# A change to a kernel

A Trainium2 kernel in Tile. Each change is traced through the code before it is run; then its result is given, and at the end why.

## The inputs

From the reference program:

~~~python
D_MODEL = 1024
BATCH = 1
SEQ = 1024
DEPTH = 1
HG_HEADS = 8
HG_DK = 128
HG_DV = D_MODEL // HG_HEADS
HG_KW = HG_HEADS * HG_DK
HG_VW = HG_HEADS * HG_DV
HG_CHUNK = 64
NSA_HEADS = 16
NSA_KV_HEADS = 4
NSA_GROUP = NSA_HEADS // NSA_KV_HEADS
NSA_DIM = 64
NSA_QW = NSA_HEADS * NSA_DIM
NSA_KVW = NSA_KV_HEADS * NSA_DIM
CMP_LEN = 32
CMP_STRIDE = 16
CMP_HIDDEN = 256
SEL_BLOCK = 64
SEL_TOPN = 8
SEL_FORCE = 1000.0
WINDOW = 512
NSA_Q_BLOCK = 32
ROPE_THETA = 10000.0
D_FF = ((8 * D_MODEL + 3 * 256 - 1) // (3 * 256)) * 256
DN_ALPHA = (2.0 * DEPTH) ** 0.25
DN_BETA = (8.0 * DEPTH) ** -0.25
LN_EPS = 1e-5
RMS_EPS = 1e-6
IN_SIZES = (HG_KW, HG_KW, HG_VW, HG_VW,
            NSA_QW, NSA_KVW, NSA_KVW, NSA_KVW, NSA_KVW, NSA_KVW, NSA_KVW,
            3 * NSA_HEADS, D_MODEL, D_MODEL)
IN_SPLITS = tuple(int(v) for v in np.cumsum(IN_SIZES)[:-1])
N_IN = int(sum(IN_SIZES))
kernel_name = 'hybrid_hgrn2_nsa_deepnorm_block'
_first_inputs = setup_inputs
~~~

The reference program's inputs, by name, type and shape:

~~~text
x: float32 [1, 1024, 1024]
positions: int32 [1, 1024]
w_in: float32 [1, 1024, 8752]
hg_lb_logits: float32 [2, 1024]
hg_norm_g: float32 [1, 128]
cmp_k_pos: float32 [1, 32, 64]
cmp_k_w1: float32 [1, 2048, 256]
cmp_k_b1: float32 [1, 256]
cmp_k_w2: float32 [1, 256, 64]
cmp_k_b2: float32 [1, 64]
cmp_v_pos: float32 [1, 32, 64]
cmp_v_w1: float32 [1, 2048, 256]
cmp_v_b1: float32 [1, 256]
cmp_v_w2: float32 [1, 256, 64]
cmp_v_b2: float32 [1, 64]
w_up_hg: float32 [1, 1024, 1024]
w_up_nsa: float32 [1, 1024, 1024]
w_o: float32 [1, 1024, 1024]
ln1_g: float32 [1, 1024]
ln1_b: float32 [1, 1024]
w_ffn_gate: float32 [1, 1024, 2816]
w_ffn_up: float32 [1, 1024, 2816]
w_ffn_down: float32 [1, 2816, 1024]
ln2_g: float32 [1, 1024]
ln2_b: float32 [1, 1024]
~~~

## The kernel

This version passes the check below. Parts that the changes do not touch are left out, as marked.

~~~python
import math
from contextlib import ExitStack, nullcontext
import numpy as np
import concourse.bass as bass
import concourse.tile as tile
from concourse import mybir
F32 = mybir.dt.float32
F32R = mybir.dt.float32r
I32 = mybir.dt.int32
AF = mybir.ActivationFunctionType
OP = mybir.AluOpType
AX = mybir.AxisListType
S = 1024
D = 1024
KT = D // 128
ST = S // 128
KV = 4
G = 4
HD = 64
HH = 8
FF = 2816
FT = FF // 128
ALPHA = 2.0 ** 0.25
NEG = -1e30
LN_EPS = 1e-5
# ... lines 26 to 31 stand in the diff
C_C0 = C_CM + 512
# ... lines 33 to 45 stand in the diff
    c[:, C_CB + 384:C_CB + 512] = tri
    c[:, C_WB:C_WB + 128] = np.where(j > i, np.float32(0), np.float32(NEG))
    c[:, C_WB + 512:C_WB + 640] = tri
    t = np.arange(8)[None, :, None] * 128 + np.arange(128)[:, None, None]
    n = np.arange(64)[None, None, :]
    ok = (16 * n + 31 <= t) & (n < 63)
    c[:, C_CM:C_CM + 512] = np.where(ok, np.float32(0), np.float32(NEG)).reshape(128, 512)
    c[:, C_C0:C_C0 + 64] = ok[:, 0].astype(np.float32)
    cur = t // 64
    k = np.arange(16)[None, None, :]
    forced = (k == 0) | (k == cur) | (k == cur - 1)
    fb = np.where(k <= cur, np.where(forced, np.float32(FORCE), np.float32(0)), np.float32(-1))
# ... lines 58 to 93 stand in the diff
    dbg = dbg or {}
    def copy(eng, o, i):
        if eng == "act":
            nc.scalar.copy(o, i)
        elif eng == "dve":
            nc.vector.tensor_copy(o, i)
        else:
            nc.gpsimd.tensor_copy(o, i)
# ... lines 102 to 104 left out
    def split(hi, lo, src, e1="act", e2="dve"):
        copy(e1, hi, src)
        sub(e2, lo, src, hi.bitcast(F32))
    def dma(o, i):
        o, i = (t.bitcast(F32) if t.dtype == F32R else t for t in (o, i))
        nc.sync.dma_start(o, i)
    def dmo(o, i):
        o, i = (t.bitcast(F32) if t.dtype == F32R else t for t in (o, i))
        nc.sync.dma_start(o, i)
    def mm3(ps, ah, al, bh, bl, start, stop):
        nc.tensor.matmul(ps, ah, bh, start=start, stop=False)
        nc.tensor.matmul(ps, ah, bl, start=False, stop=False)
        nc.tensor.matmul(ps, al, bh, start=False, stop=stop)
# ... lines 118 to 125 stand in the diff
        Rd = dram.tile([2, 2, 64, KV, 512], F32, name="Rd")
        Id = dram.tile([HH, 128, ST, 128], F32, name="Id")
        Gd = dram.tile([2, 8, 128, S], F32, name="Gd")
# ... lines 129 to 187 stand in the diff
            nc.vector.tensor_scalar(kk, kk, magic, None, op0=OP.subtract)
            rest = TWO_PI
# ... lines 190 to 195 left out
            lim = float(np.nextafter(np.float32(math.pi), np.float32(0)))
            nc.vector.tensor_scalar(ang, ang, lim, -lim, op0=OP.min, op1=OP.max)
            nc.scalar.activation(sinT, ang, AF.Sin)
            nc.scalar.activation(kk, ang, AF.Sin, scale=0.5)
# ... lines 200 to 212 stand in the diff
                    nc.vector.tensor_tensor(t[1], pb, sinT[:, sl], op=OP.mult)
                    nc.vector.tensor_tensor(t[2], pb, cosT[:, sl], op=OP.mult)
                    nc.gpsimd.tensor_tensor(t[0], t[0], t[1], op=OP.subtract)
# ... lines 216 to 222 stand in the diff
            def sink_q(kv):
                def f(half, y1, y2):
                    sl = slice(half * 512, half * 512 + 512)
                    for c, y in enumerate(halves(y1, y2)):
                        dmo(Qd[kv, 32 * c:32 * c + 32, :, sl].rearrange("d h s -> h d s"), y)
                return f
            def sink_k(br):
                def f(half, y1, y2):
                    sl = slice(half * 512, half * 512 + 512)
                    for c, y in enumerate(halves(y1, y2)):
                        r0 = 32 * (c % 2)
                        for rep in range(2):
                            dmo(Kd[br, :, c // 2, r0 + 64 * rep:r0 + 64 * rep + 32, sl], y)
                return f
            krt = [a0.tile([128, 2, 8, 64], F32, name=f"krt{j}", tag=f"krt{j}") for j in range(2)]
            def to_blocks(dst, half, src, eng):
                o = dst[:, :, :, half * 32:half * 32 + 32].rearrange("p a r m -> p m r a")
                i = src.rearrange("p (m r a) -> p m r a", r=8, a=2)
                for a in range(2):
                    if eng == "act":
                        nc.scalar.copy(o[:, :, :, a], i[:, :, :, a])
                    else:
                        nc.gpsimd.tensor_copy(o[:, :, :, a], i[:, :, :, a])
# ... lines 246 to 248 left out
            def compress_relay(kind):
                for j in range(2):
                    for a in range(2):
                        if kind == 0:
                            o = Rd[0, a, 32 * j:32 * j + 32].rearrange("d k x -> k d x")
                        else:
                            o = Rd[1, a, :, 2 * j:2 * j + 2].rearrange("d k x -> k d x")
                        dmo(o, krt[j][:, a].rearrange("p r m -> p (r m)"))
            def compress(kind, posT, w1, b1, w2, b2):
# ... lines 258 to 265 left out
                for a in range(2):
# ... lines 267 to 273 left out
                    kh = c0.tile([128, W + 8], F32R, name="kh")
                    kl = c0.tile([128, W + 8], F32R, name="kl")
                    split(kh, kl, kr)
                    def rhs(t, r):
                        o = r * 64 + a
                        return bass.AP(tensor=t.tensor, offset=t.offset + o,
                                       ap=[t.ap[0], [512, KV], [1, 64]])
                    for r4 in range(0, 8, 4):
                        w1r = c0.tile([128, 4, 256], F32, name="w1r")
                        nc.sync.dma_start(w1r, w1[:, 8 * a + r4:8 * a + r4 + 4])
                        w1h = c0.tile([128, 4, 256], F32R, name="w1h")
                        w1l = c0.tile([128, 4, 256], F32R, name="w1l")
                        split(w1h, w1l, w1r)
                        for r in range(4):
                            for j in range(2):
                                js = slice(j * 128, j * 128 + 128)
                                mm3(hps[j], w1h[:, r, js], w1l[:, r, js], rhs(kh, r4 + r), rhs(kl, r4 + r),
                                    a == 0 and r4 + r == 0, a == 1 and r4 + r == 7)
                hid = a0.tile([128, 2, KV * 64], F32, name="hid")
                for j in range(2):
                    sg = a0.tile([128, KV * 64], F32, name="sg")
# ... lines 295 to 298 left out
                if kind == 0:
# ... lines 300 to 302 left out
                    pk = ps0.tile([128, KV * 64], F32, name="hps0")
# ... lines 304 to 308 left out
                else:
                    b2r = a0.tile([1, 64], F32, name="b2r")
                    nc.sync.dma_start(b2r, b2.rearrange("d a -> a d"))
                    pv = ps0.tile([64, KV, 64], F32, name="hps0")
                    for kv in range(KV):
# ... lines 314 to 368 stand in the diff
                t = src
                nc.sync.dma_start(dbg[n], t if t.dtype == F32 else t.bitcast(F32))
# ... lines 371 to 384 stand in the diff
        lg = hc.tile([128, 2, HH], F32, name="lg")
        lt = hc.tile([128, 2, HH], F32, name="lt")
        ng = hc.tile([128, 1], F32, name="ng")
        nc.sync.dma_start(lg, lbl)
# ... lines 389 to 394 left out
        nc.vector.reciprocal(lt[:, 1], lt[:, 0])
        nc.vector.tensor_tensor(lb, lg[:, 0], lt[:, 1], op=OP.mult)
# ... lines 397 to 404 stand in the diff
        for j in range(2):
            a = hc.tile([128, 128], F32, name=f"at{j}")
            nc.vector.memset(a, 0.0)
            ats.append(a)
        def hgrn_head(h):
            vi = h1.tile([128, ST, 128], F32, name="vi")
            dma(vi, Id[h])
# ... lines 412 to 425 stand in the diff
                sg = h1.tile([128, 512], F32, name="sg", tag="sg")
                nc.scalar.activation(sg, p, AF.Tanh, scale=0.5)
                T["g", half] = h1.tile([128, 512], F32, name="g", bufs=2)
                nc.vector.scalar_tensor_tensor(T["g", half], sg, 1.0, p, op0=OP.add, op1=OP.mult)
            for half in range(2):
                f = T["f", half]
                nc.vector.tensor_scalar(f, f, lb1[:, h:h + 1], lbm[:, h:h + 1], op0=OP.mult, op1=OP.add)
# ... lines 433 to 439 stand in the diff
                nc.vector.tensor_scalar(f, f, -1.0, 1.0, op0=OP.mult, op1=OP.add)
                nc.vector.tensor_tensor_scan(b, cs[:, C_RS:C_RS + 512], b, 0.0, op0=OP.mult, op1=OP.add)
                eb = h1.tile([128, 512], F32, name="eb")
# ... lines 443 to 452 left out
                p = psp.tile([128, 512], F32, name="pj")
# ... lines 454 to 458 left out
                pot = psp.tile([128, 512], F32, name="pj")
                for pr in range(4):
# ... lines 461 to 463 left out
                    pa, pk, pkv0, pkv1 = (hps[:, 128 * j:128 * j + 128] for j in range(4))
# ... lines 465 to 473 left out
                    for e in range(2):
# ... lines 475 to 480 left out
                        sn = h1.tile([128, 128], F32, name="st", bufs=2)
                        nc.vector.scalar_tensor_tensor(sn, st, eb[:, t0 + 63:t0 + 64], pkv,
                                                       op0=OP.mult, op1=OP.add)
                        st = sn
                nc.scalar.copy(o, pot)
                nc.scalar.activation(o2, pot, AF.Square)
# ... lines 487 to 496 stand in the diff
                for j in range(4):
                    nc.tensor.transpose(p[:, j * 128:j * 128 + 128],
                                        rs[:, half * 4 + j:half * 4 + j + 1].to_broadcast([128, 128]), ident)
                o, g = T["o", half], T["g", half]
                nc.vector.scalar_tensor_tensor(o, o, ng, p, op0=OP.mult, op1=OP.mult)
                nc.gpsimd.tensor_tensor(o, o, g, op=OP.mult)
# ... lines 503 to 509 stand in the diff
                sg = h1.tile([128, 512], F32, name="sgo", tag="sg")
                nc.scalar.activation(sg, p, AF.Tanh, scale=0.5)
                dmo(Gd[which, i, :, half * 512:half * 512 + 512], sg)
        def load_kv(kv):
# ... lines 514 to 525 left out
        def unit(kv, qt, KV_):
            Q = t1.tile([128, G, 128], F32R, name="Q", bufs=2)
            dma(Q, Qd[kv, :, :, qt * 128:qt * 128 + 128])
            gt = lambda br: gates[:, qt, br * 16 + kv * 4:br * 16 + kv * 4 + 4]
            pc = t1.tile([128, G, 64], F32, name="pc", bufs=2)
            for g2 in range(2):
                ps = pss.tile([128, 512], F32, name="sc")
# ... lines 533 to 541 left out
            sm = t1.tile([128, 8, G], F32, name="sm", bufs=2)
# ... lines 543 to 578 left out
            def branch(br):
# ... lines 580 to 593 left out
                mx = t1.tile([128, G, 2], F32, name="mx", bufs=2)
                Ps = []
                for g in range(G):
                    P = t1.tile([128, S if br == 0 else 640], F32, name=f"P{br}", bufs=4)
                    for pi in range(npc):
                        ps = pss.tile([128, 512], F32, name="sc")
# ... lines 600 to 610 left out
                        else:
                            m = bb[:, :w // 64, None].to_broadcast([128, w // 64, 64])
                            po = po.rearrange("p (b s) -> p b s", s=64)
                            pi_ = pi_.rearrange("p (b s) -> p b s", s=64)
# ... lines 615 to 631 stand in the diff
                for g in range(G):
                    nc.tensor.transpose(pt[:n, g * 128:g * 128 + 128], src(g), ident)
                ph = t1.tile([128, 512], F32R, name="ph", bufs=2)
                pl = t1.tile([128, 512], F32R, name="pl", bufs=2)
# ... lines 636 to 638 left out
            pv = psv.tile([128, 512], F32, name="pv")
            Pw, kw0, nw = branch(1)
            Psl, _, ns = branch(0)
# ... lines 642 to 645 left out
            for j in range(ns):
                pv_tile(pv, lambda g: Psl[g][:, j * 128:j * 128 + 128], 128, KV_["v", 0][:, j],
                        False, j == ns - 1)
            ob = t1.tile([64, 512], F32, name="ob")
            nc.scalar.copy(ob, pv[64:128])
# ... lines 651 to 745 stand in the diff
                nc.vector.bn_stats(st6[:, j], y[:, j * 512:j * 512 + 512])
            mv = pool.tile([128, 2], F32, name="mv")
# ... lines 748 to 754 left out
        def out_projection(st, c, cc, W):
            half, j = st // 4, st % 4
            xr = n3.tile([128, 512], F32, name="xr", bufs=3)
            dma(xr, xS[st, :, cc])
            p = ps3.tile([128, 512], F32, name="p3")
# ... lines 760 to 763 left out
        def first_norm(st):
            half, j = st // 4, st % 4
            if j == 0:
                hT.append((mt if half else accp).tile([128, 2, KT, 512], F32R, name="mt"))
# ... lines 768 to 774 stand in the diff
                    k = c * 4 + q
                    nc.tensor.transpose(p[:, q * 128:q * 128 + 128], hn[:, k * 128:k * 128 + 128], ident)
# ... lines 777 to 800 stand in the diff
            return
        w4 = p2.enter_context(tc.tile_pool(name="w4", bufs=2))
        n4 = p2.enter_context(tc.tile_pool(name="n4", bufs=1))
        psg = p2.enter_context(tc.tile_pool(name="psg", bufs=2, space=bass.MemoryType.PSUM))
# ... lines 805 to 807 left out
        for f0 in range(0, FT, GS):
            fs = range(f0, min(f0 + GS, FT))
            act, wd = {}, {}
            for f in fs:
# ... lines 812 to 815 left out
                    h = w4.tile([128, KT, 128], F32R, name="wh", bufs=3)
                    l = w4.tile([128, KT, 128], F32R, name="wl", bufs=3)
# ... lines 818 to 824 left out
                for half in range(2):
                    pg = psg.tile([128, 512], F32, name="pg")
                    pu = psg.tile([128, 512], F32, name="pu")
# ... lines 828 to 841 left out
            for st in range(ST):
                ss = slice(st * 128, st * 128 + 128)
                for c in range(2):
                    cc = slice(c * 512, c * 512 + 512)
# ... lines 846 to 855 left out
def arrange(i):
# ... lines 857 to 860 left out
    def tiles(m, n):
        r, c = m.shape
        return f(m.reshape(r // 128, 128, c // n, n).transpose(2, 1, 0, 3))
    def pos_t(p):
        return f(p.reshape(2, 8, 2, 64).transpose(2, 3, 0, 1).reshape(128, 16))
    a = dict(
# ... lines 867 to 880 stand in the diff
        a[p + "b1"] = f(g(f"cmp_{p}_b1")[0].reshape(2, 128).T)
        w2 = g(f"cmp_{p}_w2")[0].reshape(2, 128, 64).transpose(1, 0, 2)
        a[p + "w2"] = f(np.concatenate([w2, w2], 2))
        a[p + "b2"] = f(g(f"cmp_{p}_b2").reshape(64, 1))
    a["wuh"] = tiles(g("w_up_hg")[0], 128)
    a["wun"] = tiles(g("w_up_nsa")[0], 128)
    a["wo"] = tiles(g("w_o")[0], 512)
    a["ln1"] = f(np.concatenate([g("ln1_g"), g("ln1_b")], 1))
    a["wfg"] = tiles(g("w_ffn_gate")[0], 128)
    a["wfu"] = tiles(g("w_ffn_up")[0], 128)
# ... lines 891 to 897 stand in the diff
    from concourse.bass_utils import run_bass_kernel_spmd
    arr = arrange(inputs)
    nc = bacc.Bacc("TRN2", target_bir_lowering=False, num_devices=1)
    arrays, args = {}, []
    for n in NAMES:
        arrays[f"in_{n}_dram"] = arr[n]
        args.append(nc.dram_tensor(f"in_{n}_dram", arr[n].shape, mybir.dt.from_np(arr[n].dtype),
                                   kind="ExternalInput").ap())
    args.append(nc.dram_tensor("out_0_dram", (1, S, D), F32, kind="ExternalOutput").ap())
# ... lines 907 to 910 left out
~~~

## The check

Each version is built for the chip and then run in the instruction-level simulator with its race detector on. The run must end, and the outputs must be finite and agree with the reference within bounds. A version can fail by a data race, a semaphore race, a deadlock, NaN or inf, wrong values, a read of memory that it has not written, or a refusal by the build. The simulator fills memory that was never written with NaN and refuses most reads of bytes that still belong to an earlier tile. Tile gives a tile its slot at its first write; tiles of one tag take their slots in the order in which the code first writes them, while other ready work may be reordered; a deadlock over slots is found when the kernel is built. The race detector takes semaphore waits and drains, with what follows from them, as order. Queue order serves between TensorE's matmuls and transposes, except in the row-tile case below; on another engine it does not order a compute instruction's write after an earlier compute instruction's read, whatever the distance. It also counts as data races, when nothing orders them, two engines on one PSUM bank and 32-partition quadrant, reads included; two matmuls from different row tiles of one tiling mode into one bank and quadrant; and two Pool instructions in which different Q7 cores both read or both write the same 16 partitions, the cores being counted from each operand's start partition. A wait on an engine's compute instruction covers its earlier compute instructions. Most reads of SBUF or PSUM bytes last written under another tensor's name are refused, padding included.

## Change 1, to the kernel above

~~~diff
--- before.py
+++ after.py
@@ -26,6 +26,7 @@
 RMS_EPS = 1e-6
 FORCE = 1000.0
 TWO_PI = 2.0 * math.pi
+A_ID, A_ON, A_IF, A_N = 0, 128, 192, 193
 C_CB = 0
 C_WB = C_CB + 512
 C_CM = C_WB + 640
@@ -33,13 +34,13 @@
 C_FB = C_C0 + 64
 C_RS = C_FB + 128
 C_HM = C_RS + 512
-C_ON = C_HM + 128
-C_IF = C_ON + 128
-C_N = C_IF + 2
-def constant_table():
-    full = np.zeros((128, 128 + C_N), np.float32)
-    full[:, :128] = np.eye(128, dtype=np.float32)
-    c = full[:, 128:]
+C_N = C_HM + 128
+def constant_tables():
+    a = np.zeros((128, A_N), np.float32)
+    a[:, :128] = np.eye(128, dtype=np.float32)
+    a[:, A_ON:A_ON + 64] = 1.0
+    a[:, A_IF] = np.tile((10000.0 ** (-np.arange(32) / 32)).astype(np.float32), 4)
+    c = np.zeros((128, C_N), np.float32)
     i = np.arange(128)[:, None]
     j = np.arange(128)[None, :]
     tri = np.where(j > i, np.float32(NEG), np.float32(0))
@@ -58,36 +59,33 @@
     c[:, C_FB:C_FB + 128] = fb.reshape(128, 128)
     c[:, C_RS:C_RS + 512] = (np.arange(512) % 64 != 0).astype(np.float32)
     c[:, C_HM:C_HM + 128] = ((i // 64 == j // 64) & (i <= j)).astype(np.float32)
-    c[:, C_ON:C_ON + 128] = 1.0
-    half = 32
-    inv = (10000.0 ** (-np.arange(half) / half)).astype(np.float32)
-    c[:, C_IF] = np.tile(inv, 4)
-    c[:, C_IF + 1] = RMS_EPS
-    return full
+    return a, c
 def rope_columns(width):
     c = np.arange(width).reshape(-1, 4, 2, 32)
     return c.transpose(0, 2, 1, 3).reshape(-1)
 OFF = dict(zip(
     ["hq", "hf", "hi", "hg", "nq", "kc", "vc", "ks", "vs", "kw", "vw", "ng", "ga", "gb"],
     np.cumsum([0, 1024, 1024, 1024, 1024, 1024, 256, 256, 256, 256, 256, 256, 48, 1024])))
-CHUNKS = {}
-def chunk_columns():
-    cols = []
+def column_order():
+    r = rope_columns(256)
+    pairs, names = [], []
     def add(name, idx):
-        idx = np.asarray(idx).reshape(-1, 128)
-        CHUNKS[name] = (len(cols), len(idx))
-        cols.extend(idx)
-    r = rope_columns(256)
+        for n, c in enumerate(np.asarray(idx).reshape(-1, 256)):
+            pairs.append(c)
+            names.append((name, n))
+    add("vc", OFF["vc"] + np.arange(256))
     add("kc", OFF["kc"] + r)
-    add("vc", OFF["vc"] + np.arange(256))
     add("ks", OFF["ks"] + r)
     add("kw", OFF["kw"] + r)
     add("nq", OFF["nq"] + rope_columns(1024))
-    for n in ("hq", "hf", "hg", "ga", "gb"):
-        add(n, OFF[n] + np.arange(1024))
-    return np.concatenate(cols)
-CHUNK_COLS = chunk_columns()
-def body(tc, xT, xS, pos, cst, wT, wV, wI, wG, lbl, normg, kpos, kw1, kb1, kw2, kb2, vpos, vw1, vb1,
+    add("vs", OFF["vs"] + np.arange(256))
+    add("vw", OFF["vw"] + np.arange(256))
+    add("hi", OFF["hi"] + np.arange(1024))
+    singles = np.concatenate([OFF[n] + np.arange(1024) for n in ("hq", "hf", "hg", "ga", "gb")])
+    return np.concatenate(pairs), {k: n for n, k in enumerate(names)}, singles
+PAIR_COLS, PAIRS, SINGLE_COLS = column_order()
+SINGLES = {n: 8 * j for j, n in enumerate(("hq", "hf", "hg", "ga", "gb"))}
+def body(tc, xT, xS, pos, csa, csb, wA, wB, wG, lbl, normg, kpos, kw1, kb1, kw2, kb2, vpos, vw1, vb1,
          vw2, vb2, wuh, wun, wo, ln1, wfg, wfu, wfd, ln2, out, dbg=None):
     nc = tc.nc
     ctx = ExitStack()
@@ -118,8 +116,11 @@
     with ctx:
         const = ctx.enter_context(tc.tile_pool(name="const", bufs=1))
         dram = ctx.enter_context(tc.tile_pool(name="dram", bufs=1, space=bass.MemoryType.DRAM))
-        ident = const.tile([128, 128], F32, name="ident")
-        nc.sync.dma_start(ident, cst[:, :128])
+        ca = const.tile([128, A_N], F32, name="ca")
+        nc.sync.dma_start(ca, csa)
+        ident = ca[:, A_ID:A_ID + 128]
+        powc = const.tile([128, 1], F32, name="powc")
+        nc.vector.memset(powc, -0.5)
         Qd = dram.tile([KV, 128, G, S], F32, name="Qd")
         Kd = dram.tile([2, KV, 2, 128, S], F32, name="Kd")
         Vd = dram.tile([8, 128, ST, 128], F32, name="Vd")
@@ -129,59 +130,64 @@
         Md = dram.tile([8, 128, S], F32, name="Md")
         Ad = dram.tile([8, 128, S], F32, name="Ad")
         Bd = dram.tile([KV, G, HD, S], F32, name="Bd")
-        px = ExitStack()
-        kc_ = px.enter_context(tc.tile_pool(name="kc_", bufs=1))
-        cs = kc_.tile([128, C_N], F32, name="cs")
-        nc.sync.dma_start(cs, cst[:, 128:])
-        xp = px.enter_context(tc.tile_pool(name="xp", bufs=1))
-        wp = px.enter_context(tc.tile_pool(name="wp", bufs=2))
-        xh = xp.tile([128, KT, S], F32R, name="xh")
-        xl = xp.tile([128, KT, S], F32R, name="xl")
-        def weights(src, n, tag=""):
-            w = wp.tile([128, KT, n], F32, name="w" + tag)
-            dma(w, src)
-            h = wp.tile([128, KT, n], F32R, name="wh" + tag)
-            l = wp.tile([128, KT, n], F32R, name="wl" + tag)
-            split(h, l, w)
-            return h, l
-        def proj_T(ps, w, half):
-            h, l = w
-            sl = slice(half * 512, half * 512 + 512)
-            for k in range(KT):
-                mm3(ps, h[:, k], l[:, k], xh[:, k, sl], xl[:, k, sl], k == 0, k == KT - 1)
-        def chunk(name, i):
-            base, n = CHUNKS[name]
-            assert i < n
-            return weights(wT[base + i], 128)
+        pk = ExitStack()
+        kc_ = pk.enter_context(tc.tile_pool(name="kc_", bufs=1))
         gates = kc_.tile([128, ST, 48], F32, name="gates")
         KC = kc_.tile([128, 2, KV * 64], F32R, name="KC")
         VC = kc_.tile([64, KV, 128], F32R, name="VC")
+        px = ExitStack()
+        xp = px.enter_context(tc.tile_pool(name="xp", bufs=1, side="right"))
+        xh = xp.tile([128, KT, S], F32R, name="xh")
+        xl = xp.tile([128, KT, S], F32R, name="xl")
+        def chunk(pool, src, n, e1="act", e2="dve"):
+            w = pool.tile([128, KT, n], F32, name="w")
+            dma(w, src)
+            h = pool.tile([128, KT, n], F32R, name="wh")
+            l = pool.tile([128, KT, n], F32R, name="wl")
+            split(h, l, w, e1, e2)
+            return h, l
+        def proj_T(ps, w, half, c0=0):
+            h, l = w
+            sl = slice(half * 512, half * 512 + 512)
+            cc = slice(c0, c0 + 128)
+            for k in range(KT):
+                mm3(ps, h[:, k, cc], l[:, k, cc], xh[:, k, sl], xl[:, k, sl], k == 0, k == KT - 1)
         p0 = ExitStack()
         with p0:
+            wpa = p0.enter_context(tc.tile_pool(name="wpa", bufs=2, side="right"))
             a0 = p0.enter_context(tc.tile_pool(name="a0", bufs=1))
             a2 = p0.enter_context(tc.tile_pool(name="a2", bufs=2))
             ps0 = p0.enter_context(tc.tile_pool(name="ps0", bufs=1, space=bass.MemoryType.PSUM))
+            def pair(name, i=0):
+                return chunk(wpa, wA[PAIRS[name, i]], 256)
+            w_first = pair("vc")
+            cosT = a0.tile([128, S], F32, name="cosT")
+            sinT = a0.tile([128, S], F32, name="sinT")
+            pt = a0.tile([128, S], I32, name="pt", tag="krt0")
+            dma(pt, pos.to_broadcast([128, S]))
+            x0x = ExitStack()
+            x0 = x0x.enter_context(tc.tile_pool(name="x0", bufs=1))
+            xr = []
+            for k in range(0, KT, 2):
+                r = x0.tile([128, 2, S], F32, name=f"xr{k}")
+                dma(r, xT[:, k:k + 2])
+                xr += [r[:, 0], r[:, 1]]
             wg = a0.tile([128, KT, 48], F32, name="wg")
-            nc.scalar.dma_start(wg, wG)
+            dma(wg, wG)
             gp = ps0.tile([128, ST, 48], F32, name="gp")
             for k in range(KT):
-                xr = a2.tile([128, S], F32, name="xr", tag="xr")
-                dma(xr, xT[:, k])
-                split(xh[:, k], xl[:, k], xr)
+                split(xh[:, k], xl[:, k], xr[k], "act", "pool" if k % 4 == 3 else "dve")
                 for st in range(ST):
-                    nc.tensor.matmul(gp[:, st], xr[:, st * 128:st * 128 + 128], wg[:, k],
+                    nc.tensor.matmul(gp[:, st], xr[k][:, st * 128:st * 128 + 128], wg[:, k],
                                      start=(k == 0 and st == 0), stop=(k == KT - 1),
                                      skip_group_check=True)
             nc.scalar.activation(gates, gp, AF.Tanh, scale=0.5)
             nc.vector.tensor_scalar(gates, gates, 0.5, 0.5, op0=OP.mult, op1=OP.add)
-            cosT = a0.tile([128, S], F32, name="cosT")
-            sinT = a0.tile([128, S], F32, name="sinT")
-            pt = a0.tile([128, S], I32, name="pt", tag="krt0")
-            nc.sync.dma_start(pt, pos.to_broadcast([128, S]))
+            x0x.close()
             ang = a0.tile([128, S], F32, name="ang", tag="krt1")
-            kk = a2.tile([128, S], F32, name="kk", tag="xr")
+            kk = a0.tile([128, S], F32, name="kk")
             nc.vector.tensor_copy(ang, pt)
-            nc.vector.tensor_scalar(ang, ang, cs[:, C_IF:C_IF + 1], None, op0=OP.mult)
+            nc.vector.tensor_scalar(ang, ang, ca[:, A_IF:A_IF + 1], None, op0=OP.mult)
             magic = 1.5 * 2.0 ** 23
             nc.vector.tensor_scalar(kk, ang, 1.0 / TWO_PI, None, op0=OP.mult)
             nc.vector.tensor_scalar(kk, kk, magic, None, op0=OP.add)
@@ -200,13 +206,13 @@
             nc.vector.tensor_tensor(kk, kk, kk, op=OP.mult)
             nc.vector.tensor_scalar(cosT, kk, -2.0, 1.0, op0=OP.mult, op1=OP.add)
             def rope(name, i, sink):
-                A, B = chunk(name, 2 * i), chunk(name, 2 * i + 1)
+                w = pair(name, i)
                 for half in range(2):
                     sl = slice(half * 512, half * 512 + 512)
                     pa = ps0.tile([128, 512], F32, name="pa", bufs=2)
                     pb = ps0.tile([128, 512], F32, name="pb", bufs=2)
-                    proj_T(pa, A, half)
-                    proj_T(pb, B, half)
+                    proj_T(pa, w, half)
+                    proj_T(pb, w, half, 128)
                     t = [a2.tile([128, 512], F32, name=f"rt{j}") for j in range(4)]
                     nc.vector.tensor_tensor(t[0], pa, cosT[:, sl], op=OP.mult)
                     nc.vector.tensor_tensor(t[3], pa, sinT[:, sl], op=OP.mult)
@@ -216,7 +222,7 @@
                     nc.gpsimd.tensor_tensor(t[2], t[2], t[3], op=OP.add)
                     sink(half, t[0], t[2])
             def halves(y1, y2):
-                r = [a2.tile([128, 512], F32R, name=f"rh{j}") for j in range(4)]
+                r = [a2.tile([128, 512], F32R, name=f"rh{j}", bufs=1) for j in range(4)]
                 split(r[0], r[2], y1)
                 split(r[1], r[3], y2)
                 return r
@@ -314,55 +320,54 @@
                         for j in range(2):
                             nc.tensor.matmul(pv[:, kv], hid[:, j, kv * 64:kv * 64 + 64],
                                              w2s[:, j, :64], start=j == 0, stop=False)
-                        nc.tensor.matmul(pv[:, kv], cs[0:1, C_ON:C_ON + 64], b2r,
+                        nc.tensor.matmul(pv[:, kv], ca[0:1, A_ON:A_ON + 64], b2r,
                                          start=False, stop=True)
                     vf = a0.tile([64, KV, 64], F32, name="vcf")
                     nc.scalar.copy(vf, pv)
                     split(VC[:, :, :64], VC[:, :, 64:], vf)
-            c0x = ExitStack()
-            c0 = c0x.enter_context(tc.tile_pool(name="c0", bufs=1))
+            c0 = p0.enter_context(tc.tile_pool(name="c0", bufs=1))
+            for half in range(2):
+                for j, nm in ((0, "pa"), (1, "pb")):
+                    pa = ps0.tile([128, 512], F32, name=nm, bufs=2)
+                    proj_T(pa, w_first, half, 128 * j)
+                    to_blocks(krt[j], half, pa, "act")
+            compress_relay(1)
             rope("kc", 0, sink_c)
             compress_relay(0)
-            for j in range(2):
-                w = chunk("vc", j)
-                for half in range(2):
-                    pa = ps0.tile([128, 512], F32, name="pa", bufs=2)
-                    proj_T(pa, w, half)
-                    to_blocks(krt[j], half, pa, "act")
-            compress_relay(1)
+            compress(1, vpos, vw1, vb1, vw2, vb2)
             rope("kw", 0, sink_k(1))
             compress(0, kpos, kw1, kb1, kw2, kb2)
             rope("ks", 0, sink_k(0))
-            compress(1, vpos, vw1, vb1, vw2, vb2)
-            def proj_S(w, st, pst):
-                h, l = w
-                sl = slice(st * 128, st * 128 + 128)
-                for k in range(KT):
-                    mm3(pst, xh[:, k, sl], xl[:, k, sl], h[:, k], l[:, k], k == 0, k == KT - 1)
-            c0x.close()
-            v0 = p0.enter_context(tc.tile_pool(name="v0", bufs=1))
-            for part in range(3):
-                src = wV if part == 0 else wI[part - 1]
-                wv = v0.tile([128, KT, 512], F32R, name="wvh")
-                wvl = v0.tile([128, KT, 512], F32R, name="wvl")
-                for k in range(KT):
-                    wr = v0.tile([128, 512], F32, name="wvr")
-                    dma(wr, src[:, k])
-                    split(wv[:, k], wvl[:, k], wr)
-                for st in range(ST):
-                    pst = ps0.tile([128, 512], F32, name="pa" if st % 2 else "pb", bufs=2)
-                    proj_S((wv, wvl), st, pst)
-                    if part == 0:
-                        vt = v0.tile([128, 8, 128], F32R, name="vt", tag="vt")
-                        split(vt[:, :, :64], vt[:, :, 64:], pst.rearrange("p (c d) -> p c d", d=64))
-                        dmo(Vd[:, :, st].rearrange("c p d -> p c d"), vt)
-                    else:
-                        it = v0.tile([128, 512], F32, name="it", tag="vt")
-                        copy("act", it, pst)
-                        dmo(Id[4 * (part - 1):4 * part, :, st].rearrange("c p d -> p c d"),
-                            it.rearrange("p (c d) -> p c d", d=128))
+            def values(name, i, evacuate):
+                h, l = pair(name, i)
+                for s2 in range(0, ST, 2):
+                    p = ps0.tile([128, 2, 256], F32, name="pa" if s2 % 4 else "pb", bufs=2)
+                    for j in range(2):
+                        sl = slice((s2 + j) * 128, (s2 + j) * 128 + 128)
+                        for k in range(KT):
+                            mm3(p[:, j], xh[:, k, sl], xl[:, k, sl], h[:, k], l[:, k], k == 0, k == KT - 1)
+                    evacuate(s2, p)
+            def sink_v(br):
+                def f(s2, p):
+                    vt = a2.tile([128, KV, 2, 128], F32R, name="vt", tag="vt", bufs=1)
+                    p_ = p.rearrange("p t (c d) -> p c t d", d=64)
+                    split(vt[:, :, :, :64], vt[:, :, :, 64:], p_)
+                    dmo(Vd[4 * br:4 * br + 4, :, s2:s2 + 2].rearrange("c p t d -> p c (t d)"),
+                        vt.rearrange("p c t d -> p c (t d)"))
+                return f
+            def sink_i(i):
+                def f(s2, p):
+                    it = a2.tile([128, 2, 2, 128], F32, name="it", tag="vt", bufs=1)
+                    copy("act", it, p.rearrange("p t (c d) -> p c t d", d=128))
+                    dmo(Id[2 * i:2 * i + 2, :, s2:s2 + 2].rearrange("c p t d -> p c (t d)"),
+                        it.rearrange("p c t d -> p c (t d)"))
+                return f
+            for br, n in enumerate(("vs", "vw")):
+                values(n, 0, sink_v(br))
             for kv in range(KV):
                 rope("nq", kv, sink_q(kv))
+            for i in range(4):
+                values("hi", i, sink_i(i))
         if "a0" in dbg:
             for n, src in (("gates", gates), ("KC", KC), ("VC", VC), ("Qd", Qd), ("Kd", Kd), ("Vd", Vd),
                            ("Id", Id)):
@@ -371,14 +376,19 @@
             px.close()
             return
         p1 = ExitStack()
-        hc = p1.enter_context(tc.tile_pool(name="hc", bufs=1))
-        h1 = p1.enter_context(tc.tile_pool(name="h1", bufs=1))
         t1 = p1.enter_context(tc.tile_pool(name="t1", bufs=1))
+        cs = t1.tile([128, C_N], F32, name="cs")
+        dma(cs, csb)
         psp = p1.enter_context(tc.tile_pool(name="psp", bufs=2, space=bass.MemoryType.PSUM))
         pss = p1.enter_context(tc.tile_pool(name="pss", bufs=2, space=bass.MemoryType.PSUM))
         pst = p1.enter_context(tc.tile_pool(name="pst", bufs=2, space=bass.MemoryType.PSUM))
         psv = p1.enter_context(tc.tile_pool(name="psv", bufs=1, space=bass.MemoryType.PSUM))
         psh = p1.enter_context(tc.tile_pool(name="psh", bufs=1, space=bass.MemoryType.PSUM))
+        p1h = ExitStack()
+        h1 = hc = p1h.enter_context(tc.tile_pool(name="h1", bufs=1))
+        wpb = px.enter_context(tc.tile_pool(name="wpb", bufs=2, side="right"))
+        def single(name, i):
+            return chunk(wpb, wB[SINGLES[name] + i], 128, "act", "pool")
         lb = hc.tile([128, HH], F32, name="lb")
         lb1 = hc.tile([128, HH], F32, name="lb1")
         lbm = hc.tile([128, HH], F32, name="lbm")
@@ -397,8 +407,6 @@
         nc.vector.tensor_scalar(lb1, lb, -0.5, 0.5, op0=OP.mult, op1=OP.add)
         nc.vector.tensor_tensor(lbm, lb, lb1, op=OP.add)
         nc.vector.tensor_scalar(ng, ng, 0.5, None, op0=OP.mult)
-        powh = hc.tile([128, 1], F32, name="powh")
-        nc.vector.memset(powh, -0.5)
         hmi = hc.tile([128, 128], I32, name="hmi")
         nc.vector.tensor_copy(hmi, cs[:, C_HM:C_HM + 128])
         ats = []
@@ -412,14 +420,14 @@
             st = h1.tile([128, 128], F32, name="st", bufs=2)
             nc.vector.memset(st, 0.0)
             T = {}
-            Wf = chunk("hf", h)
+            Wf = single("hf", h)
             for half in range(2):
                 p = psp.tile([128, 512], F32, name="pj")
                 proj_T(p, Wf, half)
                 T["f", half] = h1.tile([128, 512], F32, name="f", tag="f", bufs=3)
                 nc.scalar.activation(T["f", half], p, AF.Tanh, scale=0.5)
             yield
-            Wg = chunk("hg", h)
+            Wg = single("hg", h)
             for half in range(2):
                 p = psp.tile([128, 512], F32, name="pj")
                 proj_T(p, Wg, half)
@@ -433,7 +441,7 @@
                 b = T["b", half] = h1.tile([128, 512], F32, name="b", bufs=2)
                 nc.scalar.activation(b, f, AF.Ln)
             yield
-            Wq = chunk("hq", h)
+            Wq = single("hq", h)
             rs = h1.tile([128, 8], F32, name="rs")
             for half in range(2):
                 f, b = T["f", half], T["b", half]
@@ -487,10 +495,10 @@
                 hps = psh.tile([128, 512], F32, name="hps")
                 for j in range(4):
                     nc.tensor.matmul(hps[:, j:j + 1], o2[:, j * 128:j * 128 + 128],
-                                     cs[:, C_ON:C_ON + 1], start=True, stop=True, skip_group_check=True)
+                                     ca[:, A_ON:A_ON + 1], start=True, stop=True, skip_group_check=True)
                 r4 = rs[:, half * 4:half * 4 + 4]
                 nc.vector.tensor_scalar(r4, hps[:, :4], 1.0 / 128, RMS_EPS, op0=OP.mult, op1=OP.add)
-                nc.gpsimd.tensor_tensor(r4, r4, powh.to_broadcast([128, 4]), op=OP.pow)
+                nc.gpsimd.tensor_tensor(r4, r4, powc.to_broadcast([128, 4]), op=OP.pow)
                 yield
             for half in range(2):
                 p = psp.tile([128, 512], F32, name="pj")
@@ -503,7 +511,7 @@
                 dmo(Ad[h, :, half * 512:half * 512 + 512], o)
             yield
         def mixing_gate(which, i):
-            w = chunk("ga" if which == 0 else "gb", i)
+            w = single("ga" if which == 0 else "gb", i)
             for half in range(2):
                 p = psp.tile([128, 512], F32, name="pj")
                 proj_T(p, w, half)
@@ -615,17 +623,24 @@
                         nc.vector.tensor_tensor_reduce(po, pi_, m, 1.0, 3.0 * NEG, op0=OP.add, op1=OP.max,
                                                        accum_out=mx[:, g, pi:pi + 1])
                     if npc == 2:
-                        nc.vector.tensor_tensor(mx[:, g, 0:1], mx[:, g, 0:1], mx[:, g, 1:2], op=OP.max)
-                    nc.vector.tensor_scalar(mx[:, g, 1:2], mx[:, g, 0:1], -0.125, None, op0=OP.mult)
-                    den = sm[:, 2 + 2 * br, g:g + 1]
+                        nc.vector.tensor_scalar(mx[:, g, 1:2], mx[:, g, 0:1], mx[:, g, 1:2], -0.125,
+                                                op0=OP.max, op1=OP.mult)
+                    else:
+                        nc.vector.tensor_scalar(mx[:, g, 1:2], mx[:, g, 0:1], -0.125, None, op0=OP.mult)
+                    den = sm[:, 2 + 2 * br]
                     nc.scalar.activation(P[:, :nk], P[:, :nk], AF.Exp, scale=0.125, bias=mx[:, g, 1:2],
-                                         accum_out=den)
-                    c = sm[:, 3 + 2 * br, g:g + 1]
-                    nc.vector.tensor_scalar(c, den, 1e-30, None, op0=OP.max)
-                    nc.vector.reciprocal(c, c)
-                    nc.vector.tensor_tensor(c, c, gt(1 + br)[:, g:g + 1], op=OP.mult)
-                    nc.gpsimd.tensor_tensor(P[:, :nk], P[:, :nk], c.to_broadcast([128, nk]), op=OP.mult)
+                                         accum_out=den[:, g:g + 1])
                     Ps.append(P)
+                c = sm[:, 3 + 2 * br]
+                nc.vector.tensor_scalar(c, den, 1e-30, None, op0=OP.max)
+                nc.vector.reciprocal(c, c)
+                nc.vector.tensor_tensor(c, c, gt(1 + br), op=OP.mult)
+                for g in range(G):
+                    P, cg = Ps[g], c[:, g:g + 1]
+                    if g == G - 1:
+                        nc.scalar.activation(P[:, :nk], P[:, :nk], AF.Copy, scale=cg)
+                    else:
+                        nc.gpsimd.tensor_tensor(P[:, :nk], P[:, :nk], cg.to_broadcast([128, nk]), op=OP.mult)
                 return Ps, k0 // 128, nk // 128
             def pv_tile(pv, src, n, lhs, first, last):
                 pt = pst.tile([128, 512], F32, name="pt")
@@ -651,95 +666,108 @@
             nc.vector.tensor_tensor(ob, pv[0:64], ob, op=OP.add)
             dmo(Bd[kv, :, :, qt * 128:qt * 128 + 128].rearrange("g d s -> d g s"),
                 ob.rearrange("p (g s) -> p g s", g=G))
-        heads = [hgrn_head(h) for h in range(HH)]
         def filler():
             for h in range(HH):
-                yield from hgrn_head(h)
-                mixing_gate(0, h)
-                yield
-                mixing_gate(1, h)
-                yield
+                for _ in hgrn_head(h):
+                    yield 14.0
+                for which in range(2):
+                    mixing_gate(which, h)
+                    yield 10.4
+            p1h.close()
+            px.close()
+            begin_up()
+            for m in range(KT):
+                up_a(m)
+                yield 10.4
+        def tiles_of(qt):
+            return qt + 1 + min(qt + 1, 5)
+        U = {}
+        pu = ExitStack()
+        def begin_up():
+            U["ab"] = pu.enter_context(tc.tile_pool(name="ab", bufs=8, side="right"))
+            U["wq"] = pu.enter_context(tc.tile_pool(name="wq", bufs=2, side="right"))
+            U["sg"] = pu.enter_context(tc.tile_pool(name="sg_", bufs=2, side="right"))
+            U["a"] = [load_split(Ad[k]) for k in range(KT)]
+        def load_split(src):
+            r = U["sg"].tile([128, S], F32, name="abr")
+            dma(r, src)
+            h = U["ab"].tile([128, S], F32R, name="abh")
+            l = U["ab"].tile([128, S], F32R, name="abl")
+            split(h, l, r, "act", "pool")
+            return h, l
+        def up(pool, name, w, A, half):
+            p = pool.tile([128, 512], F32, name=name)
+            sl = slice(half * 512, half * 512 + 512)
+            for k in range(KT):
+                h, l = A[k]
+                mm3(p, w[0][:, k], w[1][:, k], h[:, sl], l[:, sl], k == 0, k == KT - 1)
+            return p
+        def up_a(m):
+            w = chunk(U["wq"], wuh[m], 128, "act", "pool")
+            for half in range(2):
+                sl = slice(half * 512, half * 512 + 512)
+                gt_ = U["sg"].tile([128, 512], F32, name="gt")
+                dma(gt_, Gd[0, m, :, sl])
+                p = up(psp, "pj", w, U["a"], half)
+                t = U["sg"].tile([128, 512], F32, name="mg")
+                nc.vector.scalar_tensor_tensor(t, gt_, 1.0, p, op0=OP.add, op1=OP.mult)
+                dmo(Md[m, :, sl], t)
         fill = filler()
-        units = [(kv, qt) for kv in range(KV) for qt in range(ST)]
+        units = [(kv, qt) for kv in range(KV) for qt in (7, 0, 6, 1, 5, 2, 4, 3)]
         KV_ = None
-        steps = HH * 7
-        done = 0
+        total_u = sum(tiles_of(qt) + 3 for _, qt in units)
+        total_f = HH * (5 * 14.0 + 2 * 10.4) + KT * 10.4
+        du = df = 0.0
+        last_kv = -1
         for n, (kv, qt) in enumerate(units):
-            if qt == 0:
+            if kv != last_kv:
                 KV_ = load_kv(kv)
+                last_kv = kv
             unit(kv, qt, KV_)
-            while done * len(units) < steps * (n + 1):
-                next(fill, None)
-                done += 1
+            du += tiles_of(qt) + 3
+            while df * total_u < total_f * du:
+                v = next(fill, None)
+                if v is None:
+                    break
+                df += v
         for _ in fill:
             pass
         p1.close()
-        px.close()
+        pk.close()
         if "a1" in dbg:
             for n, src in (("Ad", Ad), ("Bd", Bd), ("Gd", Gd)):
                 nc.sync.dma_start(dbg[n], src)
             return
         p2 = ExitStack()
         mt = p2.enter_context(tc.tile_pool(name="mt", bufs=1))
-        pr_ = ExitStack()
-        mtb = pr_.enter_context(tc.tile_pool(name="mtb", bufs=1, side="right"))
-        p2a = ExitStack()
-        ab = p2a.enter_context(tc.tile_pool(name="ab", bufs=1))
-        wq = p2a.enter_context(tc.tile_pool(name="wq", bufs=2))
-        sg_ = p2a.enter_context(tc.tile_pool(name="sg_", bufs=2))
-        ps2 = p2a.enter_context(tc.tile_pool(name="ps2", bufs=4, space=bass.MemoryType.PSUM))
-        def load_split(src, nm):
-            h = ab.tile([128, KT, S], F32R, name="abh")
-            l = ab.tile([128, KT, S], F32R, name="abl")
-            for k in range(KT):
-                r = sg_.tile([128, S], F32, name="abr")
-                dma(r, src(k))
-                split(h[:, k], l[:, k], r)
-            return h, l
-        def weights2(src):
-            w = wq.tile([128, KT, 128], F32, name="w")
-            dma(w, src)
-            h = wq.tile([128, KT, 128], F32R, name="wh")
-            l = wq.tile([128, KT, 128], F32R, name="wl")
-            split(h, l, w)
-            return h, l
+        p3 = ExitStack()
+        mtb = p3.enter_context(tc.tile_pool(name="mtb", bufs=1))
+        w3 = p3.enter_context(tc.tile_pool(name="w3", bufs=1))
+        ps2x = ExitStack()
+        ps2 = ps2x.enter_context(tc.tile_pool(name="ps2", bufs=4, space=bass.MemoryType.PSUM))
+        ps3 = p3.enter_context(tc.tile_pool(name="ps3", bufs=2, space=bass.MemoryType.PSUM))
         mh = [p.tile([128, 2, KT, 512], F32R, name="mt") for p in (mt, mtb)]
         Bf = Bd.rearrange("k g d s -> (k g d) s")
-        for which in range(2):
-            ah, al = load_split((lambda k: Ad[k]) if which == 0 else
-                                (lambda k: Bf[k * 128:k * 128 + 128]), "ab")
-            for m in range(KT):
-                wh_, wl_ = weights2((wuh if which == 0 else wun)[m])
-                gt_ = sg_.tile([128, S], F32, name="gt")
-                dma(gt_, Gd[which, m])
-                for half in range(2):
-                    sl = slice(half * 512, half * 512 + 512)
-                    p = ps2.tile([128, 512], F32, name="p2")
-                    for k in range(KT):
-                        mm3(p, wh_[:, k], wl_[:, k], ah[:, k, sl], al[:, k, sl], k == 0, k == KT - 1)
-                    if which == 0:
-                        t = sg_.tile([128, 512], F32, name="mg")
-                        nc.vector.scalar_tensor_tensor(t, gt_[:, sl], 1.0, p, op0=OP.add, op1=OP.mult)
-                        dmo(Md[m, :, sl], t)
-                    else:
-                        t = sg_.tile([128, 512], F32, name="mg")
-                        m1 = sg_.tile([128, 512], F32, name="m1")
-                        dma(m1, Md[m, :, sl])
-                        nc.vector.scalar_tensor_tensor(t, gt_[:, sl], 1.0, p, op0=OP.add, op1=OP.mult)
-                        nc.gpsimd.tensor_tensor(t, t, m1, op=OP.add)
-                        nc.scalar.activation(mh[half][:, 0, m], t, AF.Copy, scale=0.5)
-                        nc.vector.scalar_tensor_tensor(mh[half][:, 1, m], t, 0.5,
-                                                       mh[half][:, 0, m].bitcast(F32),
-                                                       op0=OP.mult, op1=OP.subtract)
-        p2a.close()
-        accp = p2.enter_context(tc.tile_pool(name="accp", bufs=1))
+        U["b"] = [load_split(Bf[k * 128:k * 128 + 128]) for k in range(KT)]
+        for m in range(KT):
+            w = chunk(U["wq"], wun[m], 128)
+            for half in range(2):
+                sl = slice(half * 512, half * 512 + 512)
+                gt_ = U["sg"].tile([128, 512], F32, name="gt")
+                dma(gt_, Gd[1, m, :, sl])
+                m1 = U["sg"].tile([128, 512], F32, name="m1")
+                dma(m1, Md[m, :, sl])
+                p = up(ps2, "p2", w, U["b"], half)
+                t = U["sg"].tile([128, 512], F32, name="mg")
+                nc.vector.scalar_tensor_tensor(t, gt_, 1.0, p, op0=OP.add, op1=OP.mult)
+                nc.gpsimd.tensor_tensor(t, t, m1, op=OP.add)
+                nc.scalar.activation(mh[half][:, 0, m], t, AF.Copy, scale=0.5)
+                nc.vector.scalar_tensor_tensor(mh[half][:, 1, m], t, 0.5, mh[half][:, 0, m].bitcast(F32),
+                                               op0=OP.mult, op1=OP.subtract)
+        pu.close()
+        accp = p2.enter_context(tc.tile_pool(name="accp", bufs=1, side="right"))
         acc = accp.tile([128, ST, D], F32, name="acc")
-        p3 = ExitStack()
-        w3 = p3.enter_context(tc.tile_pool(name="w3", bufs=1))
-        n3 = p3.enter_context(tc.tile_pool(name="n3", bufs=2))
-        ps3 = p3.enter_context(tc.tile_pool(name="ps3", bufs=2, space=bass.MemoryType.PSUM))
-        powc = accp.tile([128, 1], F32, name="powc")
-        nc.vector.memset(powc, -0.5)
+        n3 = p3.enter_context(tc.tile_pool(name="n3", bufs=2, side="right"))
         def norm(y, gb, o, pool, eng):
             st6 = pool.tile([128, 2, 6], F32, name="st6")
             for j in range(2):
@@ -768,7 +796,7 @@
             y = acc[:, st]
             hn = n3.tile([128, D], F32, name="hn")
             norm(y, g1, hn, n3, None)
-            nc.gpsimd.tensor_scalar(y, hn, ALPHA, None, op0=OP.mult)
+            nc.scalar.activation(y, hn, AF.Copy, scale=ALPHA)
             for c in range(2):
                 p = ps3.tile([128, 512], F32, name="pt3")
                 for q in range(4):
@@ -777,24 +805,24 @@
                 t = hT[half][:, :, c * 4:c * 4 + 4, j * 128:j * 128 + 128]
                 p_ = p.rearrange("p (k s) -> p k s", k=4)
                 split(t[:, 0], t[:, 1], p_)
-        g1 = w3.tile([128, 2 * D], F32, name="g1")
+        g1 = n3.tile([128, 2 * D], F32, name="g1", bufs=1)
         dma(g1, ln1.to_broadcast([128, 2 * D]))
         hT = []
         for c in range(2):
             cc = slice(c * 512, c * 512 + 512)
             W = []
             for k in range(KT):
-                r = n3.tile([128, 512], F32, name="wor", bufs=3)
+                r = w3.tile([128, 512], F32, name="wor", bufs=2)
                 dma(r, wo[c, :, k])
-                w = w3.tile([128, 2, 512], F32R, name="wo", bufs=10)
+                w = w3.tile([128, 2, 512], F32R, name="wo", bufs=8)
                 split(w[:, 0], w[:, 1], r)
                 W.append(w)
             for st in range(ST):
                 out_projection(st, c, cc, W)
                 if c:
                     first_norm(st)
+        ps2x.close()
         p3.close()
-        pr_.close()
         if "a3" in dbg:
             nc.sync.dma_start(dbg["acc"], acc)
             p2.close()
@@ -867,14 +895,13 @@
         xT=f(x.T.reshape(KT, 128, S).transpose(1, 0, 2)),
         xS=f(x.reshape(ST, 128, D)),
         pos=f(g("positions").reshape(1, S)),
-        cst=constant_table(),
-        wT=tiles(w[:, CHUNK_COLS], 128),
-        wV=tiles(np.concatenate([w[:, OFF[n]:OFF[n] + 256] for n in ("vs", "vw")], 1), 512)[0],
-        wI=tiles(w[:, OFF["hi"]:OFF["hi"] + 1024], 512),
+        wA=tiles(w[:, PAIR_COLS], 256),
+        wB=tiles(w[:, SINGLE_COLS], 128),
         wG=tiles(w[:, OFF["ng"]:OFF["ng"] + 48], 48)[0],
         lbl=f(g("hg_lb_logits").reshape(2, HH, 128).transpose(2, 0, 1)),
         normg=f(g("hg_norm_g").reshape(128, 1)),
     )
+    a["csa"], a["csb"] = constant_tables()
     for p in ("k", "v"):
         a[p + "pos"] = pos_t(g(f"cmp_{p}_pos")[0])
         a[p + "w1"] = f(g(f"cmp_{p}_w1")[0].reshape(16, 128, 256).transpose(1, 0, 2))
@@ -891,7 +918,7 @@
     a["wfd"] = f(g("w_ffn_down")[0].reshape(FT, 128, D))
     a["ln2"] = f(np.concatenate([g("ln2_g"), g("ln2_b")], 1))
     return a
-NAMES = ["xT", "xS", "pos", "cst", "wT", "wV", "wI", "wG", "lbl", "normg", "kpos", "kw1", "kb1", "kw2",
+NAMES = ["xT", "xS", "pos", "csa", "csb", "wA", "wB", "wG", "lbl", "normg", "kpos", "kw1", "kb1", "kw2",
          "kb2", "vpos", "vw1", "vb1", "vw2", "vb2", "wuh", "wun", "wo", "ln1", "wfg", "wfu", "wfd", "ln2"]
 def kernel(**inputs):
     import concourse.bacc as bacc
~~~

### Trace

1. Hunks in order.
 - Tables: `cst` splits into `ca` (193 columns, const) and `cs` (`C_N` columns, now in `t1`).
 - Columns: `wT/wV/wI` become `wA` (256-wide pairs) and `wB` (128-wide singles).
 - Pools: `kc_` stays left, `xp`, `wpa` and `wpb` go right. `x0` holds four raw x tiles. `rh` tags drop to bufs=1.
 - Phase 0: "vc" comes first, `compress(1)` before `compress(0)`, and `c0` stays open to the end of `p0`. `values` replaces `proj_S` and pool `v0`.
 - Phase 1: pools `t1`, then `h1`. Head and gate weights come from `single`. The denominators are batched over g, and g=3 is scaled on ScalarE.
 - Filler: it closes `p1h` and `px`, opens `ab`, `wq`, `sg_` on the right and runs `up_a`.
 - Phase 2: `mtb`, `w3`, `ps2`, `ps3` open before the second up projection; `accp` and `n3` come afterwards on the right.
 - Inputs and `NAMES` follow.

2. Columns. 256-wide chunks in order: vc 0, kc 1, ks 2, kw 3, nq 4..7, vs 8, vw 9, hi 10..13. `PAIRS[name, i]` gives exactly these. The five single groups are 1024 wide, so 8 chunks each, and `SINGLES` holds 0, 8, 16, 24, 32. Argument order in `body` and `NAMES` agrees: pos, csa, csb, wA, wB, wG.

3. Are the constants present before use? `ca` is loaded whole, 0..192. `A_ON:A_ON+64` supplies the [1,64] bias row and the ones column. `A_IF` is column 192. `cs` is loaded first in `t1`, and the printed phase 0 lines no longer read it. The unseen lines 258-265 and 295-308 cannot be checked.

4. PSUM. `ps0`: gp 1, pa 2, pb 2, hps0 and (from `hps[j]`) hps1 make 7 banks. Phase 1: 2+2+2+1+1 = 8. Phase 2: ps2 4, plus ps3 tags p3 and pt3 at 2 each, = 8. In `values`, p[:, 0] finishes its 24 matmuls before p[:, 1] starts in the same bank. The second start clears bits, not data, as the Trainium skill's PSUM page has it, so the finished half survives.

5. Value layouts. `sink_v` at s2=0: p is [128,2,256], viewed p c t d with 4 heads of 64. The high part goes to vt[..., :64], the low part to vt[..., 64:], then to `Vd[4*br:4*br+4, :, 0:2]`. `sink_i` writes two heads per pair: i=0 gives 0..1, i=3 gives 6..7. All of `Id` is covered.

6. Softmax batching. `den` is [128,4], and each g fills its own column through `accum_out` before `c` is formed. `Ps` takes P with bufs=4 and G=4, so none is recycled before the scaling. The fused scalar op does max with mx[...,1:2] then times -0.125, which equals the old pair. It overwrites its own pointer scalar, one element per partition, within one instruction. All operands are SBUF; Pool receives no PSUM.

7. Filler order. After head 7 and its gates, `h1` closes (top of the left SBUF stack), then `wpb` and `xp` on the right. `up_a` reads `Ad[k]` and `Gd[0, m]`, all written by then, and `psp` is still open. `KV_` is reloaded whenever kv changes, since `last_kv` starts at -1. `ab` has 8 slots per tag, and U["b"] reuses them only after U["a"] was read in `up_a(7)`; `for _ in fill` finishes that first. No slot cycle shows.

8. Space in phase 2, in bytes per partition, while `pu` is open.
 Left: const 772+4 = 776. `mt` 2·8·512·4 = 32768. `mtb` 32768. `w3`: wor 2048·2 = 4096, wo 4096·8 = 32768, so 36864. Left total 103176.
 Right: `ab` 4096·8·2 = 65536. `wq`: w, wh, wl 4096 each, bufs=2, so 24576. `sg_`: abr 8192, gt 4096, mg 4096, m1 4096, so 20480. Right total 110592.
 Sum: 213768. The SBUF page gives 224 KiB active less 16 KiB scratch, about 208 KiB = 212992. The sum is 776 over before padding. Does any line close `pu` earlier? `pu.close()` stands after the up loop, while `w3` is entered before it, so the two pools' lifetimes overlap.

9. Could `w3` be charged only from its first tile, after `pu.close()`? That rests on the allocator; the Trainium skill does not say. Phase 0 gives a second measure with overlapping use.
 const 776, `kc_` 1536+2048+2048 = 5632, `xp` 65536, `wpa` 8192·3·2 = 49152.
 `a0` printed: cosT and sinT 8192, krt 8192, kk 4096, wg 1536, hid 2048, sg 1024, vcf 1024, b2r 256 = 26368.
 `a2`: rt 16384, rh 8192, vt 4096 = 28672.
 `c0`: kh and kl 2056·4 = 8224 each (the rhs pattern reaches element 2048, so W = 2048), w1r/w1h/w1l 12288, and `kr` of the same shape 8224 if it has its own tag there = 36960.
 Sum: 213096, already 104 over, with `w2s` and other unseen tiles to add. The home of `kr` is left out, so this total is likely, not certain.

10. The same sum for the earlier kernel: const 512, kc_ 16136, xp 65536, wp 24576, a0 22272, a2 40960, v0 38912 = 208904 plus the unseen tiles. That leaves about 4 KB, consistent with a version that fits. The change doubles the weight chunks (24576 to 49152) and recovers less elsewhere.

11. Pool order. `ps2` is entered before `ps3`, yet `ps2x.close()` runs before `p3.close()`, so the lower PSUM pool is released under a live upper one. If pools form a stack, this too is refused; the rule is not printed. The SBUF closings are last-in-first-out on each side.

12. Weighing. Columns, layouts, softmax and slot reuse close on printed lines, and no data fault was found. Both SBUF totals exceed 212992 bytes, the phase 2 one from fully printed tiles, and the PSUM release order adds a further doubt. Any of these would be met at build time, ahead of any run. The forecast is a refusal for space, with doubt left over the exact limit and over when a pool is charged.

Verdict before the run: the build refuses it (chance of passing: 30 in 100).

### Result

The version was refused by the build.

~~~text
ValueError: Not enough space for pool "c0" with 36.09375 kb per partition, max_allocated=0 in MemoryType.SB. There was 33.65625 kb per partition left
  Pool allocated at kernel.py:328
  line 935, in kernel: body(tc, *args)
  line 116, in body: with ctx:
~~~

## Why change 1 failed

Another version passed the same check. Against the failing version:

~~~diff
--- before.py
+++ after.py
@@ -284,13 +284,13 @@
                         o = r * 64 + a
                         return bass.AP(tensor=t.tensor, offset=t.offset + o,
                                        ap=[t.ap[0], [512, KV], [1, 64]])
-                    for r4 in range(0, 8, 4):
-                        w1r = c0.tile([128, 4, 256], F32, name="w1r")
-                        nc.sync.dma_start(w1r, w1[:, 8 * a + r4:8 * a + r4 + 4])
-                        w1h = c0.tile([128, 4, 256], F32R, name="w1h")
-                        w1l = c0.tile([128, 4, 256], F32R, name="w1l")
+                    for r4 in range(0, 8, 2):
+                        w1r = c0.tile([128, 2, 256], F32, name="w1r")
+                        nc.sync.dma_start(w1r, w1[:, 8 * a + r4:8 * a + r4 + 2])
+                        w1h = c0.tile([128, 2, 256], F32R, name="w1h")
+                        w1l = c0.tile([128, 2, 256], F32R, name="w1l")
                         split(w1h, w1l, w1r)
-                        for r in range(4):
+                        for r in range(2):
                             for j in range(2):
                                 js = slice(j * 128, j * 128 + 128)
                                 mm3(hps[j], w1h[:, r, js], w1l[:, r, js], rhs(kh, r4 + r), rhs(kl, r4 + r),
@@ -743,9 +743,9 @@
         p3 = ExitStack()
         mtb = p3.enter_context(tc.tile_pool(name="mtb", bufs=1))
         w3 = p3.enter_context(tc.tile_pool(name="w3", bufs=1))
+        ps3 = p3.enter_context(tc.tile_pool(name="ps3", bufs=2, space=bass.MemoryType.PSUM))
         ps2x = ExitStack()
         ps2 = ps2x.enter_context(tc.tile_pool(name="ps2", bufs=4, space=bass.MemoryType.PSUM))
-        ps3 = p3.enter_context(tc.tile_pool(name="ps3", bufs=2, space=bass.MemoryType.PSUM))
         mh = [p.tile([128, 2, KT, 512], F32R, name="mt") for p in (mt, mtb)]
         Bf = Bd.rearrange("k g d s -> (k g d) s")
         U["b"] = [load_split(Bf[k * 128:k * 128 + 128]) for k in range(KT)]
@@ -755,7 +755,7 @@
                 sl = slice(half * 512, half * 512 + 512)
                 gt_ = U["sg"].tile([128, 512], F32, name="gt")
                 dma(gt_, Gd[1, m, :, sl])
-                m1 = U["sg"].tile([128, 512], F32, name="m1")
+                m1 = U["sg"].tile([128, 512], F32, name="m1", bufs=1)
                 dma(m1, Md[m, :, sl])
                 p = up(ps2, "p2", w, U["b"], half)
                 t = U["sg"].tile([128, 512], F32, name="mg")
~~~

The build places pool `c0` while `const`, `kc_`, `xp`, `wpa`, `a0` and `a2` are still open. The rule, from the message, is that all pools open together must fit in a partition.

`c0` is `kh` and `kl` 2056·4 = 8224 each, `w1r`, `w1h`, `w1l` 4096 each, and 8224 more, likely `kr`: 36960 bytes, the reported 36.09375 KB. Left were 33.65625 KB = 34464, so it is 2496 short.

The change spent that room. `pair` loads 256-wide chunks, so the weight pool grows from 24576 to 49152 bytes. Moving `cs` out and `bufs=1` on `rh` return less. In the passing kernel `wp` held 24576, and the largest late pool, `v0`, fitted.

The repair's `w1r`, `w1h`, `w1l` of `[128, 2, 256]` halve 12288 to 6144. `c0` becomes 30816 and fits: a cure, with the same products in smaller loads. `m1` with `bufs=1` saves 2048, taking the second up projection from 213768 to 211720, below 212992. `ps3` is now entered before `ps2`, so the pool closed first is the upper one. Whether those two would have been refused alone is not run.

On a chip. The build refuses this version, so no program exists and nothing reaches a chip.

The trace in hindsight. Step 9 decided it: 213096 bytes in phase 0, with 36960 for `c0`, exactly the message's figure. It rested on left-out lines for `kr` and the other unseen tiles. The message fixes 34464 left; against about 212,800 that means about 178,300 in use, and the printed tiles give 176136, so the unseen ones with padding would come to about 2,200. Step 12 leaned on the phase 2 sum as the firmer one, but the build met phase 0 first. The sum in step 8 (776 over) and the release order in step 11 stay untested; the passing version has neither, since it cuts `m1` and enters `ps3` before `ps2`. When a pool is charged also stays open.

To carry over. When weight chunks are widened in a pool with bufs=2, or a pool is kept open to the end of its phase, add up in bytes every pool open at the same point, on both sides, and compare with about 208 KiB per partition.
